# A change to a kernel

A Trainium2 kernel in Tile. Each change is traced through the code before it is run; then its result is given, and at the end why.

## The inputs

From the reference program:

~~~python
D_MODEL = 1024
BATCH = 1
SEQ = 256
DEPTH = 1
MEM_LEN = 256
DA_HEADS = 8
DA_DK = D_MODEL // (2 * DA_HEADS)
DA_DV = 2 * DA_DK
Q_BLOCK = 128
RET_HEADS = 4
RET_DV = D_MODEL // RET_HEADS
RET_DK = RET_DV // 2
RET_CHUNK = 128
MEM_HEADS = 4
MEM_DH = D_MODEL // MEM_HEADS
N_BRANCH = 3
BRANCH_W = D_MODEL
N_GROUPS = 4
EXPERTS_PER_GROUP = 4
N_EXPERTS = N_GROUPS * EXPERTS_PER_GROUP
EXPERT_TOPK = 2
D_FF_EXPERT = D_MODEL // 2
DEEPNORM_ALPHA = (2.0 * DEPTH) ** 0.25
DEEPNORM_BETA = (8.0 * DEPTH) ** -0.25
EPS = 1e-5
SPLIT_SIZES = (DA_HEADS * 2 * DA_DK, DA_HEADS * 2 * DA_DK, DA_HEADS * DA_DV,
               RET_HEADS * RET_DK, RET_HEADS * RET_DK, RET_HEADS * RET_DV, RET_HEADS * RET_DV,
               MEM_HEADS * MEM_DH, N_BRANCH * D_MODEL)
SPLIT_POINTS = tuple(int(v) for v in np.cumsum(SPLIT_SIZES)[:-1])
IN_WIDTH = int(sum(SPLIT_SIZES))
VALUE_SLOTS = (2, 5)
kernel_name = 'hybrid_diffattn_retention_memxattn_hmoe_deepnorm'
~~~

The reference program's inputs, by name, type and shape:

~~~text
x: float32 [1, 256, 1024]
mem: float32 [1, 256, 1024]
w_in: float32 [1, 1024, 10240]
b_gate: float32 [1, 3072]
w_mem_kv: float32 [1, 1024, 2048]
da_lambda: float32 [1, 4, 64]
da_norm_g: float32 [1, 128]
ret_gn_g: float32 [1, 1024]
ret_gn_b: float32 [1, 1024]
w_branch: float32 [1, 3, 1024, 1024]
w_o: float32 [1, 1024, 1024]
ln1_g: float32 [1, 1024]
ln1_b: float32 [1, 1024]
w_rg: float32 [1, 1024, 4]
b_rg: float32 [1, 4]
w_re: float32 [1, 1024, 16]
b_re: float32 [1, 16]
w1: float32 [1, 16, 1024, 512]
w3: float32 [1, 16, 1024, 512]
w2: float32 [1, 16, 512, 1024]
ln2_g: float32 [1, 1024]
ln2_b: float32 [1, 1024]
~~~

## The kernel

This version passes the check below. Parts that the changes do not touch are left out, as marked.

~~~python
import math
from contextlib import ExitStack
import concourse.bass as bass
import concourse.tile as tile
from concourse import mybir
from concourse._compat import with_exitstack
from concourse.masks import make_identity
F32 = mybir.dt.float32
F32R = mybir.dt.float32r
BF16 = mybir.dt.bfloat16
I32 = mybir.dt.int32
AF = mybir.ActivationFunctionType
OP = mybir.AluOpType
AX = mybir.AxisListType
PSUM = bass.MemoryType.PSUM
T, D = 256, 1024
KC = D // 128
NT = T // 128
ALPHA = 2.0 ** 0.25
EPS = 1e-5
LAM0 = 0.2
DA_H, RET_H, MEM_H = 8, 4, 4
NE = 16
FF = 512
SLOTS = 64
BIG = 1e30
RAW_BUFS = 6
HL_BUFS = 5
WARM = 40
PLAIN = (1, 3, 5, 7, 9, 11, 13)
FALLBACK = True
class Weights:
    def __init__(self, nc, pools, halves, plain=()):
        self.nc = nc
        self.raw_p, self.hl_p, self.region = pools
        self.halves = halves
        self.plain = set(plain)
        self.n = 2 * len(halves)
        self.raw, self.hl, self.where = {}, {}, {}
        self.loaded = 0
        self.ready = 0
        self.lent = set()
    def load(self, where=None, parts=1):
        if self.loaded == len(self.halves) or (where is not None and where not in self.lent):
            return
        i = self.loaded
        if where is None:
            t = self.raw_p.tile([128, 4, 512], F32, name="raw")
        else:
            t = self.region(where, [128, 4, 512], name="lraw")
        s = 4 // parts
        for k in range(0, 4, s):
            self.nc.sync.dma_start(t[:, k:k + s, :], self.halves[i][:, k:k + s, :])
        self.raw[i], self.where[i] = t, where
        self.loaded += 1
    def lend(self, where):
        self.lent.add(where)
        self.load(where)
    def take_back(self, where):
        self.lent.discard(where)
    def free(self, i):
        del self.raw[i]
        self.load(self.where[i])
    def view(self, j):
        return self.raw[j // 2][:, 2 * (j % 2):2 * (j % 2) + 2, :]
    def fill(self, limit):
        nc = self.nc
        while self.ready < self.n and len(self.hl) < limit and self.ready // 2 in self.raw:
            j = self.ready
            self.ready += 1
            if j // 2 in self.plain:
                continue
            r = self.view(j)
            hi = self.hl_p.tile([128, 2, 512], F32R, name="hi")
            lo = self.hl_p.tile([128, 2, 512], F32R, name="lo")
            nc.scalar.copy(hi, r)
            nc.vector.tensor_sub(lo, r, hi)
            self.hl[j] = (hi, lo)
            if j % 2 == 1:
                self.free(j // 2)
    def parts(self, j):
        return (self.view(j),) if j // 2 in self.plain else self.hl[j]
    def used(self, j):
        if j // 2 in self.plain:
            if j % 2 == 1:
                self.free(j // 2)
        else:
            del self.hl[j]
def half_views(w):
    v = w.rearrange("(k p) n -> p k n", p=128)
    n = v.shape[1]
    return [v[:, i:i + 4, :] for i in range(0, n, 4)]
# ... lines 93 to 112 left out
):
    nc = tc.nc
    ctx.enter_context(tc.manual_schedule())
    consts = ctx.enter_context(tc.tile_pool(name="consts", bufs=1))
    reg = ctx.enter_context(tc.tile_pool(name="reg", bufs=1))
    raw_p = ctx.enter_context(tc.tile_pool(name="rawp", bufs=RAW_BUFS))
    hl_p = ctx.enter_context(tc.tile_pool(name="hlp", bufs=HL_BUFS))
    work = ctx.enter_context(tc.tile_pool(name="work", bufs=2))
    tags = {"mp": ("wA", 3), "daz": ("wA", 3), "sig": ("wB", 3), "mpT": ("wB", 3), "daT": ("wC", 2), "dao": ("wC", 2),
            "daa": ("wD", 2)}
    def temp(shape, name, dt=F32):
        tag, bufs = tags[name]
        return work.tile(shape, dt, name=name, tag=tag, bufs=bufs)
    small = ctx.enter_context(tc.tile_pool(name="small", bufs=3))
    psum = ctx.enter_context(tc.tile_pool(name="psum", bufs=4, space=PSUM))
    def region(i, shape, dt=F32, name="r"):
        return reg.tile(shape, dt, name=f"{name}_{i}", tag=f"R{i}")
    def bank(tag, shape, bufs=4):
        t = psum.tile([128, 512], F32, name=tag, tag=tag, bufs=bufs)
        if shape is None:
            return t
        a, b = shape
        return t.rearrange("p (a b) -> p a b", a=a)
    win = w_in[0]
    wkv = w_mem_kv[0]
    wbr = w_branch[0]
    names, halves = [], []
    def block(w, c0):
        return half_views(w[:, c0:c0 + 512])
    def add(kind, g, src, c0):
        names.append((kind, g))
        halves.extend(block(src, c0))
# ... lines 145 to 167 left out
    def expert_halves(e):
        return (half_views(w1[0, e]), half_views(w3[0, e]), block(w2[0, e], 0) + block(w2[0, e], 512))
# ... lines 170 to 179 left out
    W = Weights(nc, (raw_p, hl_p, region), halves, plain)
    cols_t = consts.tile([128, 24 + 8 + 8 + 1 + 16], F32, name="cols_t")
    mraw = raw_p.tile([128, KC, T], F32, name="raw")
    mv_ = memT.rearrange("(k p) t -> p k t", p=128)
    nc.sync.dma_start(mraw[:, 0:2], mv_[:, 0:2])
    W.load(parts=2)
    for k in range(2, KC, 2):
        nc.sync.dma_start(mraw[:, k:k + 2], mv_[:, k:k + 2])
    W.load()
    xraw = raw_p.tile([128, KC, T], F32, name="raw")
    nc.sync.dma_start(xraw, xT.rearrange("(k p) t -> p k t", p=128))
    for _ in range(RAW_BUFS - 4):
        W.load()
    nc.scalar.dma_start(cols_t, cols)
    lam_t = temp([128, 4, 64], "daz")
    nc.scalar.dma_start(lam_t, bass.AP(tensor=da_lambda.tensor, offset=da_lambda.offset, ap=[[0, 128], [1, 256]]))
    br_t = consts.tile([128, 20], F32, name="br_t")
    nc.scalar.dma_start(br_t, bass.AP(tensor=b_r.tensor, offset=b_r.offset, ap=[[0, 128], [1, 20]]))
    def split_to(hi, lo, src, step):
        n = src.shape[1]
        for k in range(0, n, step):
            nc.scalar.copy(hi[:, k:k + step], src[:, k:k + step])
            nc.vector.tensor_sub(lo[:, k:k + step], src[:, k:k + step], hi[:, k:k + step])
    mh = region(2, [128, KC, T], F32R, "mh")
    ml = region(3, [128, KC, T], F32R, "ml")
    split_to(mh, ml, mraw, 2)
    xh = region(0, [128, KC, T], F32R, "xh")
    xl = region(1, [128, KC, T], F32R, "xl")
    ident = consts.tile([128, 128], F32, name="ident")
    make_identity(nc, ident)
    fold = consts.tile([128, 64], F32, name="fold")
    nc.gpsimd.tensor_add(fold, ident[:, 0:64], ident[:, 64:128])
    dist = consts.tile([128, 384], F32, name="dist")
    nc.gpsimd.iota(dist[:, 0:256], pattern=[[-1, 256]], base=128, channel_multiplier=1, allow_small_or_imprecise_dtypes=True)
    nc.gpsimd.affine_select(out=dist[:, 0:256], in_=dist[:, 0:256], pattern=[[-1, 256]], compare_op=OP.is_ge,
                            fill=BIG, base=128, channel_multiplier=1)
    nc.gpsimd.tensor_copy(dist[:, 256:384], dist[:, 128:256])
    rel = temp([128, 256], "daa")
    nc.gpsimd.iota(rel, pattern=[[1, 256]], base=0, channel_multiplier=-1, allow_small_or_imprecise_dtypes=True)
    nc.gpsimd.affine_select(out=rel, in_=rel, pattern=[[1, 256]], compare_op=OP.is_ge, fill=1e5, base=0,
                            channel_multiplier=-1)
    decay = reg.tile([128, RET_H, 256], F32, name="decay", tag="sel")
    for h in range(RET_H):
        nc.scalar.activation(decay[:, h, :], rel, AF.Exp, scale=math.log(1.0 - 2.0 ** (-5.0 - h)))
    before = consts.tile([128, 128], BF16, name="before")
    nc.gpsimd.memset(before, 1.0)
    nc.gpsimd.affine_select(out=before, in_=before, pattern=[[1, 128]], compare_op=OP.is_gt, fill=0.0, base=0,
                            channel_multiplier=-1)
    ones = consts.tile([128, 128], BF16, name="ones")
    nc.gpsimd.memset(ones, 1.0)
    lower = consts.tile([128, 4, 4], F32, name="lower")
    nc.gpsimd.memset(lower, 1.0)
    nc.gpsimd.affine_select(out=lower, in_=lower, pattern=[[1, 4], [-1, 4]], compare_op=OP.is_gt, fill=0.0, base=0,
                            channel_multiplier=0)
    mhalf = consts.tile([128, 2], F32, name="mhalf")
    nc.gpsimd.memset(mhalf, -0.5)
    slot1 = consts.tile([128, SLOTS], F32, name="slot1")
    nc.gpsimd.iota(slot1, pattern=[[1, SLOTS]], base=1, channel_multiplier=0, allow_small_or_imprecise_dtypes=True)
    lprod = temp([128, 2, 64], "daT")
    nc.vector.tensor_mul(lprod, lam_t[:, 0:4:2, :], lam_t[:, 1:4:2, :])
    lsum = small.tile([128, 2], F32, name="lsum", bufs=1)
    nc.vector.reduce_sum(lsum, lprod, axis=AX.X)
    lexp = small.tile([128, 2], F32, name="lexp", bufs=1)
    nc.scalar.activation(lexp, lsum, AF.Exp)
    neglam = consts.tile([128, 1], F32, name="neglam")
    nc.vector.tensor_sub(neglam, lexp[:, 1:2], lexp[:, 0:1])
    nc.vector.tensor_scalar(neglam, neglam, -LAM0, None, op0=OP.add)
    W.fill(2)
    split_to(xh, xl, xraw, 2)
    del mraw, xraw
    W.load()
    W.load()
    W.fill(HL_BUFS)
    mm = {}
    def stationary(j, first, hi, lo, ah, al, k0):
        if first:
            mm[j // 4] = [bank("mm", (2, 256)) for _ in range(2)]
        for kk in range(2):
            k = k0 + kk
            for c in range(4):
                p = mm[j // 4][c // 2][:, c % 2, :]
                cs = slice(c * 128, c * 128 + 128)
                for i, (w, a) in enumerate(((hi, ah), (hi, al), (lo, ah))):
                    nc.tensor.matmul(p, w[:, kk, cs], a[:, k, :], start=(k == 0 and i == 0 and c % 2 == 0),
                                     stop=(k == KC - 1 and i == 2), skip_group_check=True)
    def moving(j, first, hi, lo, ah, al, k0):
        if first:
            mm[j // 4] = [bank("mm", None) for _ in range(2)]
        for kk in range(2):
            k = k0 + kk
            for t in range(NT):
                p = mm[j // 4][t]
                ts = slice(t * 128, t * 128 + 128)
                for i, (w, a) in enumerate(((hi, ah), (lo, ah), (hi, al))):
                    nc.tensor.matmul(p, a[:, k, ts], w[:, kk, :], start=(k == 0 and i == 0),
                                     stop=(k == KC - 1 and i == 2))
    R = {}
    R["mk"] = region(4, [128, KC, T], name="mk")
    R["mq"] = region(6, [128, KC, T], name="mq")
    R["mv"] = region(5, [128, NT, D], name="mv")
    def copy_out(dst, src, scale, eng):
        if eng == 0:
            nc.scalar.activation(dst, src, AF.Copy, scale=scale)
        elif scale == 1.0:
            nc.vector.tensor_copy(dst, src)
        else:
            nc.vector.tensor_scalar(dst, src, scale, None, op0=OP.mult)
    def evac_T(key, g, banks, scale):
        for i, p in enumerate(banks):
            c = 4 * g + 2 * i
            copy_out(R[key][:, c:c + 2, :], p, scale, i)
    def evac_rows(key, g, banks):
        for t, p in enumerate(banks):
            copy_out(R[key][:, t, 512 * g:512 * g + 512], p, 1.0, t)
    def evac(kind, g, banks):
        if kind in ("mk", "rq", "dk"):
# ... lines 296 to 302 left out
        elif kind in ("mv", "dv", "rv"):
# ... lines 304 to 310 left out
                nc.vector.tensor_mul(R["yr"][:, c:c + 2, :], s, R["yr"][:, c:c + 2, :])
# ... lines 312 to 319 left out
        elif kind[0] == "b":
            n = int(kind[1])
            for i, p in enumerate(banks):
# ... lines 323 to 329 left out
                if n == 1:
                    nc.scalar.copy(R["oh"][:, c, :], R["merged"][:, c, :])
                    nc.vector.tensor_sub(R["ol"][:, c, :], R["merged"][:, c, :], R["oh"][:, c, :])
    side = {}
    def at(slot, f, *a):
        side.setdefault(slot, []).append((f, a))
    def rsqrt_eps(dst, src, scale=1.0):
        nc.vector.tensor_scalar(dst, src, scale, EPS, op0=OP.mult, op1=OP.add)
        nc.gpsimd.tensor_tensor(dst, dst, mhalf[:, 0:dst.shape[1]], op=OP.pow)
    M = {}
    def mem_scores(h, t):
        if t == 0:
            M[h, "s"] = bank("sd", (2, 256))
        for i in range(2):
            nc.tensor.matmul(M[h, "s"][:, t, :], R["mq"][:, 2 * h + i, t * 128:t * 128 + 128],
                             R["mk"][:, 2 * h + i, :], start=(i == 0), stop=(i == 1))
    def mem_softmax(h):
        s = M.pop((h, "s"))
        st = small.tile([128, 4, 2], F32, name="mst")
        nc.vector.reduce_max(st[:, 0, :], s, axis=AX.X)
        nc.vector.tensor_scalar(st[:, 1, :], st[:, 0, :], -1.0, None, op0=OP.mult)
        p = temp([128, 2, 256], "mp")
        for t in range(NT):
            nc.scalar.activation(p[:, t, :], s[:, t, :], AF.Exp, bias=st[:, 1, t:t + 1], accum_out=st[:, 2, t:t + 1])
        nc.vector.reciprocal(st[:, 3, :], st[:, 2, :])
        for t in range(NT):
            nc.vector.tensor_scalar(p[:, t, :], p[:, t, :], st[:, 3, t:t + 1], None, op0=OP.mult)
        M[h, "p"] = p
    def mem_transpose(h):
        p = M.pop((h, "p"))
        b = bank("sd", (2, 256))
        for m in range(2):
            for t in range(NT):
                nc.tensor.transpose(b[:, m, t * 128:t * 128 + 128], p[:, t, m * 128:m * 128 + 128], ident)
        pT = temp([128, 2, 256], "mpT")
        nc.scalar.copy(pT, b)
        M[h, "pT"] = pT
    def mem_av(h, e):
        if e == 0:
            M[h, "y"] = bank("sd", (2, 256))
        for m in range(2):
            c = 256 * h + 128 * e
            nc.tensor.matmul(M[h, "y"][:, e, :], R["mv"][:, m, c:c + 128], M[h, "pT"][:, m, :],
                             start=(m == 0), stop=(m == 1))
        if e == 1:
            y = M.pop((h, "y"))
            if h == 0:
                R["ym"] = region(7, [128, KC, T], name="ym")
            nc.vector.tensor_copy(R["ym"][:, 2 * h:2 * h + 2, :], y)
    A = {}
    slopes = [2.0 ** (-8.0 * (h + 1.0) / DA_H) for h in range(DA_H)]
    def da_scores(h):
        s = [bank("sd", None) for _ in range(2)]
        for c in range(2):
            ps = slice(64 * c, 64 * c + 64)
            nc.tensor.matmul(s[c][:, 0:256], R["dq"][ps, h, 128:256], R["dk"][ps, h, :], start=True, stop=True)
        for c in range(2):
            ps = slice(64 * c, 64 * c + 64)
            nc.tensor.matmul(s[c][:, 256:384], R["dq"][ps, h, 0:128], R["dk"][ps, h, 0:128], start=True, stop=True)
        z = temp([128, 2, 384], "daz")
        for c in range(2):
            nc.vector.scalar_tensor_tensor(z[:, c, :], dist, -slopes[h], s[c][:, 0:384], op0=OP.mult, op1=OP.add)
        A[h, "z"] = z
    def da_softmax(h):
        z = A[h, "z"]
        st = small.tile([128, 4, 4], F32, name="dst")
        nc.vector.reduce_max(st[:, 0, 0:2], z[:, :, 0:256], axis=AX.X)
        nc.vector.reduce_max(st[:, 0, 2:4], z[:, :, 256:384], axis=AX.X)
        nc.vector.tensor_scalar(st[:, 1, :], st[:, 0, :], -1.0, None, op0=OP.mult)
        for i in range(4):
            ks = slice(0, 256) if i < 2 else slice(256, 384)
            nc.scalar.activation(z[:, i % 2, ks], z[:, i % 2, ks], AF.Exp, bias=st[:, 1, i:i + 1],
                                 accum_out=st[:, 2, i:i + 1])
        A[h, "st"] = st
    def da_combine(h):
        z, st = A.pop((h, "z")), A.pop((h, "st"))
        nc.vector.reciprocal(st[:, 3, :], st[:, 2, :])
        nc.vector.tensor_scalar(st[:, 0, 0:4:2], st[:, 3, 1:4:2], neglam, None, op0=OP.mult)
        a = temp([128, 384], "daa")
        for t, ks in ((0, slice(0, 256)), (1, slice(256, 384))):
            nc.vector.tensor_scalar(a[:, ks], z[:, 1, ks], st[:, 0, 2 * t:2 * t + 1], None, op0=OP.mult)
            nc.vector.scalar_tensor_tensor(a[:, ks], z[:, 0, ks], st[:, 3, 2 * t:2 * t + 1], a[:, ks],
                                           op0=OP.mult, op1=OP.add)
        A[h, "a"] = a
    def da_transpose(h):
        a = A.pop((h, "a"))
        b = bank("sd", None)
        for i in range(3):
            nc.tensor.transpose(b[:, i * 128:i * 128 + 128], a[:, i * 128:i * 128 + 128], ident)
        aT = temp([128, 384], "daT")
        nc.scalar.copy(aT, b[:, 0:384])
        A[h, "aT"] = aT
    def da_av(h):
        aT = A.pop((h, "aT"))
        vs = slice(128 * h, 128 * h + 128)
        b = bank("sd", None)
        nc.tensor.matmul(b[:, 0:128], aT[:, 256:384], R["dv"][:, 0, vs], start=True, stop=True)
        for m in range(2):
            nc.tensor.matmul(b[:, 128:256], aT[:, 128 * m:128 * m + 128], R["dv"][:, m, vs], start=(m == 0),
                             stop=(m == 1))
        st = small.tile([128, 2], F32, name="dss")
        o = temp([128, 2, 128], "dao")
        for t in range(NT):
            nc.scalar.activation(o[:, t, :], b[:, 128 * t:128 * t + 128], AF.Square, accum_out=st[:, t:t + 1])
        rs = small.tile([128, 2], F32, name="drs")
        rsqrt_eps(rs, st, 1.0 / 128)
        for t in range(NT):
            nc.vector.tensor_scalar(o[:, t, :], b[:, 128 * t:128 * t + 128], rs[:, t:t + 1], None, op0=OP.mult)
        A[h, "o"] = o
    def da_out(h):
        o = A.pop((h, "o"))
        b = bank("sd", None)
        for t in range(NT):
            nc.tensor.transpose(b[:, 128 * t:128 * t + 128], o[:, t, :], ident)
        if h == 0:
            R["yd"] = region(6, [128, KC, T], name="yd")
        nc.vector.tensor_scalar(R["yd"][:, h, :], b[:, 0:256], cols_t[:, 40:41], 1.0 - LAM0, op0=OP.mult, op1=OP.mult)
    G = {}
    def ret_scores(h):
        b = bank("sd", None)
        nc.tensor.matmul(b[:, 0:256], R["rk"][:, h, 0:128], R["rq"][:, h, :], start=True, stop=True)
        nc.tensor.matmul(b[:, 256:384], R["rk"][:, h, 128:256], R["rq"][:, h, 128:256], start=True, stop=True)
        s = temp([128, 384], "daa")
        nc.vector.tensor_mul(s[:, 0:256], b[:, 0:256], decay[:, h, :])
        nc.vector.tensor_mul(s[:, 256:384], b[:, 256:384], decay[:, h, 0:128])
        G[h, "s"] = s
    def ret_av(h):
        s = G.pop((h, "s"))
        vs = slice(256 * h, 256 * h + 256)
        b = bank("sd", (2, 256))
        nc.tensor.matmul(b[:, 0, :], s[:, 0:128], R["rv"][:, 0, vs], start=True, stop=True)
        nc.tensor.matmul(b[:, 1, :], s[:, 128:256], R["rv"][:, 0, vs], start=True, stop=False)
        nc.tensor.matmul(b[:, 1, :], s[:, 256:384], R["rv"][:, 1, vs], start=False, stop=True)
        o = temp([128, 2, 256], "mp")
        for t in range(NT):
            bs = small.tile([128, 6], F32, name="bns")
            mv = small.tile([128, 2], F32, name="bnm")
            rs = small.tile([128, 1], F32, name="bnr")
            nc.vector.bn_stats(bs, b[:, t, :])
            nc.vector.bn_aggr(mv, bs)
            rsqrt_eps(rs, mv[:, 1:2])
            nc.vector.tensor_scalar(o[:, t, :], b[:, t, :], mv[:, 0:1], rs, op0=OP.subtract, op1=OP.mult)
        G[h, "o"] = o
    def ret_out(h):
        o = G.pop((h, "o"))
        b = bank("sd", (2, 256))
        for e in range(2):
            for t in range(NT):
                nc.tensor.transpose(b[:, e, t * 128:t * 128 + 128], o[:, t, e * 128:e * 128 + 128], ident)
        if h == 0:
            R["yr"] = region(7, [128, KC, T], name="yr")
        for e in range(2):
            c = 2 * h + e
            nc.scalar.activation(R["yr"][:, c, :], b[:, e, :], AF.Identity, scale=cols_t[:, 24 + c:25 + c],
                                 bias=cols_t[:, 32 + c:33 + c])
    def late_loads():
        R["xt"] = region(5, [128, NT, D], name="xt")
        nc.gpsimd.dma_start(R["xt"], x[0].rearrange("(t p) d -> p t d", p=128))
        R["ln1"] = region(4, [128, 2, D], name="ln1")
        nc.gpsimd.dma_start(R["ln1"], bass.AP(tensor=ln.tensor, offset=ln.offset, ap=[[0, 128], [1, 2 * D]]))
        R["wr"] = temp([128, KC, 20], "daa")
        nc.gpsimd.dma_start(R["wr"], w_r.rearrange("(k p) n -> p k n", p=128))
    wrg = consts.tile([128, KC, 2, 20], F32, name="wrg")
    wsum = consts.tile([128, 2, 20], F32, name="wsum")
    def router_consts():
        for n in range(2):
            c = 41 + 8 * n
            nc.vector.tensor_mul(wrg[:, :, n, :], R["wr"], cols_t[:, c:c + 8, None].to_broadcast([128, KC, 20]))
        b = bank("sd", None)
        onesf = temp([128, 128], "daT")
        nc.gpsimd.memset(onesf, 1.0)
        for k in range(KC):
            nc.tensor.matmul(b[:, 0:40], onesf, wrg[:, k].rearrange("p a n -> p (a n)"), start=(k == 0),
                             stop=(k == KC - 1))
        nc.vector.tensor_copy(wsum, b[:, 0:40].rearrange("p (a n) -> p a n", a=2))
        nc.vector.tensor_add(wsum[:, 1, :], wsum[:, 1, :], br_t)
    slot = {}
    for gi, (kind, g) in enumerate(names):
        slot[kind, g] = 4 * gi
    def done(kind, g):
        return slot[kind, g] + 4
    for h in range(MEM_H):
        s = done("mv", 0) + 4 * h if h < 2 else done("mv", 1) + 4 * (h - 2)
        at(s, mem_scores, h, 0)
        at(s + 1, mem_scores, h, 1)
        at(s + 1, mem_softmax, h)
        at(s + 4, mem_transpose, h)
        at(s + 6, mem_av, h, 0)
        at(s + 7, mem_av, h, 1)
    for h in range(DA_H):
        s = done("dv", 0) + 3 * h if h < 4 else done("dv", 1) + 3 * (h - 4)
        at(s, da_scores, h)
        at(s + 1, da_softmax, h)
        at(s + 2, da_combine, h)
        at(s + 4, da_transpose, h)
        at(s + 6, da_av, h)
        at(s + 9, da_out, h)
    for h in range(RET_H):
        s = done("rv", 1) + 2 + 3 * h
        at(s, ret_scores, h)
        at(s + 2, ret_av, h)
        at(s + 5, ret_out, h)
    at(slot["b0", 0], late_loads)
    at(slot["g1", 0], router_consts)
    def split_y(key):
        R["fh"] = region(8, [128, KC, T], F32R, name="fh")
        R["fl"] = region(9, [128, KC, T], F32R, name="fl")
        src = R[key]
        for k in range(0, KC, 2):
            nc.scalar.copy(R["fh"][:, k:k + 2, :], src[:, k:k + 2, :])
            nc.vector.tensor_sub(R["fl"][:, k:k + 2, :], src[:, k:k + 2, :], R["fh"][:, k:k + 2, :])
    def start_group(kind, g):
        if g:
            return
        if kind == "dq":
            R["dq"] = region(2, [128, KC, T], name="dq")
            R["dk"] = region(3, [128, KC, T], name="dk")
            R["dv"] = region(8, [128, NT, D], name="dv")
        elif kind == "rq":
            t = region(4, [128, KC, T], name="rqk")
            R["rq"], R["rk"] = t[:, 0:4, :], t[:, 4:8, :]
        elif kind == "rv":
            R["rv"] = region(5, [128, NT, D], name="rv")
        elif kind == "b2":
            R["merged"] = region(3, [128, KC, T], name="merged")
        elif kind == "b1":
            R["oh"] = region(0, [128, KC, T], F32R, "oh")
            R["ol"] = region(1, [128, KC, T], F32R, "ol")
    def pre_group(kind, g):
        if g:
            return
        if kind == "b2":
            split_y("ym")
        elif kind == "b0":
            split_y("yd")
        elif kind == "b1":
            split_y("yr")
    nproj = 4 * len(names)
    for j in range(nproj):
        kind, g = names[j // 4]
        first = j % 4 == 0
        if first:
            start_group(kind, g)
        hi, lo = W.parts(j)
        if kind[0] == "m" and kind != "mq":
            ah, al = mh, ml
        elif kind[0] == "b":
            ah, al = R["fh"], R["fl"]
        else:
            ah, al = xh, xl
        f = moving if kind in ("mv", "dv", "rv") else stationary
        f(j, first, hi, lo, ah, al, 2 * (j % 4))
        W.used(j)
        if j % 4 == 3:
            evac(kind, g, mm.pop(j // 4))
        W.fill(HL_BUFS)
        for fn, a in side.pop(j, []):
            fn(*a)
        if j % 4 == 2 and j + 2 < nproj:
            pre_group(*names[j // 4 + 1])
    assert not side
    xt, ln1 = R["xt"], R["ln1"]
    z = [[bank("mm", None) for _ in range(2)] for _ in range(NT)]
    x1 = region(6, [128, NT, D], name="x1")
    x1h = region(8, [128, NT, D], F32R, "x1h")
    x1l = region(9, [128, NT, D], F32R, "x1l")
    preT = region(2, [128, KC, T], name="preT")
    L = small.tile([128, NT, 20], F32, name="L", bufs=1)
    def wo_mm(i, t):
        hi, lo = W.parts(nproj + i)
        hf = (i // 2) % 2
        for kk in range(2):
            k = 4 * (i // 4) + 2 * (i % 2) + kk
            ts = slice(t * 128, t * 128 + 128)
            for n, (w, a) in enumerate(((hi, R["oh"]), (lo, R["oh"]), (hi, R["ol"]))):
                nc.tensor.matmul(z[t][hf], a[:, k, ts], w[:, kk, :], start=(k == 0 and n == 0),
                                 stop=(k == KC - 1 and n == 2))
    def ln_sum(tmp, add, res):
        st = small.tile([128, 2, 6], F32, name="lnst")
        mv = small.tile([128, 2], F32, name="lnmv")
        rs = small.tile([128, 1], F32, name="lnrs")
        for h in range(2):
            hs = slice(512 * h, 512 * h + 512)
            nc.vector.scalar_tensor_tensor(tmp[:, hs], res[:, hs], ALPHA, add[h], op0=OP.mult, op1=OP.add)
            nc.vector.bn_stats(st[:, h, :], tmp[:, hs])
        nc.vector.bn_aggr(mv, st)
        rsqrt_eps(rs, mv[:, 1:2])
        return mv, rs
    def ln_scale(dst, tmp, gb, mv, rs):
        for h in range(2):
            hs = slice(512 * h, 512 * h + 512)
            nc.vector.scalar_tensor_tensor(dst[:, hs], tmp[:, hs], mv[:, 0:1], gb[:, 0, hs], op0=OP.subtract,
                                           op1=OP.mult)
        for h in range(2):
            hs = slice(512 * h, 512 * h + 512)
            nc.vector.scalar_tensor_tensor(dst[:, hs], dst[:, hs], rs, gb[:, 1, hs], op0=OP.mult, op1=OP.add)
    def raw_logits(t):
        lb = bank("sd", None)
        for h in range(2):
            b = bank("sd", (4, 128))
            for i in range(4):
                k = 4 * h + i
                nc.tensor.transpose(b[:, i, :], xt[:, t, k * 128:k * 128 + 128], ident)
            nc.scalar.copy(preT[:, 4 * h:4 * h + 4, t * 128:t * 128 + 128], b)
            for k in range(4 * h, 4 * h + 4):
                nc.tensor.matmul(lb[:, 0:20], preT[:, k, t * 128:t * 128 + 128], wrg[:, k, 0, :], start=(k == 0),
                                 stop=(k == KC - 1))
        return lb
    def logits(t, lb, mv, rs):
        nrs = small.tile([128, 1], F32, name="nrs")
        nc.vector.tensor_scalar(nrs, rs, -1.0, None, op0=OP.mult)
        q = small.tile([128, 20], F32, name="lq")
        nc.vector.scalar_tensor_tensor(q, wsum[:, 0, :], mv[:, 0:1], lb[:, 0:20], op0=OP.mult, op1=OP.subtract)
        nc.vector.scalar_tensor_tensor(L[:, t, :], q, nrs, wsum[:, 1, :], op0=OP.mult, op1=OP.add)
    def warm(n):
        wp = bank("sd", None)
        for i in range(n):
            nc.tensor.matmul(wp[:, 0:128], ones, ones, start=True, stop=True)
    warm_t = small.tile([128, 1], F32, name="warm_t", bufs=1)
    nc.scalar.activation(warm_t, cols_t[:, 0:1], AF.Exp)
    for i in range(4):
        for t in range(NT):
            wo_mm(i, t)
        W.used(nproj + i)
        W.fill(HL_BUFS)
    W.lend(7)
    for i in range(4, 8):
        wo_mm(i, 0)
    s0 = ln_sum(xt[:, 0], z[0], xt[:, 0])
    for i in range(4, 8):
        wo_mm(i, 1)
        W.used(nproj + i)
    l0 = raw_logits(0)
    ln_scale(x1[:, 0], xt[:, 0], ln1, *s0)
    logits(0, l0, *s0)
    s1 = ln_sum(xt[:, 1], z[1], xt[:, 1])
    l1 = raw_logits(1)
    warm(WARM)
    nc.scalar.copy(x1h[:, 0], x1[:, 0])
    nc.gpsimd.tensor_sub(x1l[:, 0], x1[:, 0], x1h[:, 0])
    ln_scale(x1[:, 1], xt[:, 1], ln1, *s1)
    logits(1, l1, *s1)
    nc.scalar.copy(x1h[:, 1], x1[:, 1])
    def st_tile(shape, name, dt=F32):
        return small.tile(shape, dt, name=name, bufs=1)
    Lg = L.rearrange("p t (g i) -> p (t g) i", i=4)
    vi = Lg[:, :, :, None].to_broadcast([128, 10, 4, 4])
    vj = Lg[:, :, None, :].to_broadcast([128, 10, 4, 4])
    gt = st_tile([128, 10, 4, 4], "gt")
    eq = st_tile([128, 10, 4, 4], "eq")
    nc.vector.tensor_tensor(eq, vj, vi, op=OP.is_equal)
    nc.vector.tensor_tensor(gt, vj, vi, op=OP.is_gt)
    nc.vector.tensor_mul(eq, eq, lower[:, None, :, :].to_broadcast([128, 10, 4, 4]))
    nc.vector.tensor_add(gt, gt, eq)
    rank = st_tile([128, NT, 5, 4], "rank")
    nc.vector.reduce_sum(rank.rearrange("p t g i -> p (t g) i"), gt, axis=AX.X)
    goh = st_tile([128, NT, 4], "goh")
    nc.vector.tensor_scalar(goh, rank[:, :, 0, :], 0.0, None, op0=OP.is_equal)
    Am = st_tile([128, NT, 4, 4], "Am", BF16)
    for t in range(NT):
        nc.vector.scalar_tensor_tensor(Am[:, t], rank[:, t, 1:5, :], 2.0, goh[:, t, :, None].to_broadcast([128, 4, 4]),
                                       op0=OP.is_lt, op1=OP.mult)
    Af = Am.rearrange("p t g e -> p t (g e)")
    pb = bank("sd", None)
# ... lines 694 to 698 left out
    place = consts.tile([128, NT, NE], F32, name="place")
    nc.vector.scalar_tensor_tensor(place, pb[:, 0:32].rearrange("p (t e) -> p t e", t=NT), 1.0, Af, op0=OP.add,
                                   op1=OP.mult)
    counts = consts.tile([128, NE + 1], I32, name="counts")
    Cw = consts.tile([128, NT, NE], F32, name="Cw")
# ... lines 704 to 714 left out
        of = o.rearrange("p n t g e -> p n t (g e)")
# ... lines 716 to 738 left out
    B = {}
    def batch_select(key, entries):
        s = reg.tile([128, NT, 4, 2, SLOTS], F32R, name="sel", tag="sel")
# ... lines 742 to 746 left out
        else:
            for i, (e, base) in enumerate(entries):
                q = small.tile([128, NT], F32, name="plc")
# ... lines 750 to 754 left out
    def batch_gather(key, i):
# ... lines 756 to 759 left out
        k0, part = 2 * (i // 2), i % 2
        src = x1l if part else x1h
        s = B[key, "S"]
        b = bank("sd", (2, 256))
        for kk in range(2):
            k = k0 + kk
            for t in range(NT):
                nc.tensor.matmul(b[:, kk, :], src[:, t, k * 128:k * 128 + 128], s[:, t, :, 0, :], start=(t == 0),
                                 stop=(t == 1))
        v = b.rearrange("p k (e s) -> p k e s", e=4)
        for n in range(2):
            nc.scalar.copy(B[key, "xg", n][:, k0:k0 + 2, :, part, :], v[:, :, 2 * n:2 * n + 2, :])
    st_ring = region(5, [128, 8, T], F32R, "st")
    def batch_dup(key):
        for t in range(NT):
            nc.gpsimd.tensor_copy(B[key, "S"][:, t, :, 1, :], B[key, "S"][:, t, :, 0, :])
    def batch_back(key, i, e):
        s = B[key, "S"].bitcast(F32).rearrange("p t e a s -> p t e (a s)")
        b = bank("sd", None)
        for t in range(NT):
            nc.tensor.transpose(b[:, t * 128:t * 128 + 128], s[:, t, i, :], ident)
        for t in range(NT):
            nc.tensor.matmul(b[:, 256:257], s[:, t, i, :], Cw[:, t, e:e + 1], start=(t == 0), stop=(t == 1))
        B[key, "ST", i] = st_ring[:, 4 * (key % 2) + i, :]
        nc.scalar.copy(B[key, "ST", i], b[:, 0:256])
        c = small.tile([128, 1], F32, name="cslot", bufs=8)
        nc.vector.tensor_copy(c, b[:, 256:257])
        B[key, "c", i] = c
    acc = []
    started = [False]
    E = {"ny": 0}
    def up(wq, j0, key, i, name, extra=None):
        p = bank("sd", None)
        for q in range(4):
            hi, lo = wq.parts(j0 + q)
            for kk in range(2):
                k = 2 * q + kk
                a = B[key, "xg", i // 2][:, k, i % 2].rearrange("p a s -> p (a s)")
                for n, w in enumerate((hi, lo)):
                    nc.tensor.matmul(p, a, w[:, kk, :], start=(k == 0 and n == 0), stop=(k == KC - 1 and n == 1))
            wq.used(j0 + q)
            if q == 3:
# ... lines 802 to 807 left out
    def fold_T(p, r, n):
        for f in range(4):
            nc.tensor.matmul(p[:, n, f * SLOTS:f * SLOTS + SLOTS], r[:, f * 128:f * 128 + 128], fold, start=True,
                             stop=True)
    def act_h(p, plain):
        sh = temp([128, 256], "dao")
        nc.scalar.activation(sh, p[:, 0, :], AF.Silu)
        hm = temp([128, 4, SLOTS], "daa")
        nc.vector.tensor_mul(hm, sh.rearrange("p (f s) -> p f s", f=4), p[:, 1, :].rearrange("p (f s) -> p f s", f=4))
        if plain:
            return hm
        hh = temp([128, 4, 2, SLOTS], "sig", F32R)
        nc.scalar.copy(hh[:, :, 0, :], hm)
        nc.vector.tensor_sub(hh[:, :, 1, :], hm, hh[:, :, 0, :])
        return hh
    def down(wq, j0, hh, c, plain, extra=None):
# ... lines 824 to 845 left out
        return y, rows
    def scatter(y, rows, st, halves=(0, 1)):
        if not acc:
            acc.extend([[bank("mm", None) for _ in range(2)] for _ in range(NT)])
        for h in halves:
            for t in range(NT):
                for n in range(2):
                    nc.tensor.matmul(acc[t][h], st[0:rows, t * 128:t * 128 + 128], y[0:rows, h, n, :],
                                     start=(not started[0] and n == 0), stop=True, skip_group_check=True)
    late = {}
    def when(e, s, f, *a):
        late.setdefault(12 * e + s, []).append((f, a))
# ... lines 858 to 866 left out
    def pieces(e, s0):
        def f(q):
            for fn, a in late.pop(12 * e + s0 + q, []):
                fn(*a)
        return f
# ... lines 872 to 933 left out
def kernel(**inputs):
# ... lines 935 to 950 left out
    for name, a in feeds.items():
        a = np.ascontiguousarray(a)
        arrays[f"in_{name}_dram"] = a
        args.append(nc.dram_tensor(f"in_{name}_dram", a.shape, mybir.dt.from_np(a.dtype), kind="ExternalInput").ap())
    args.append(nc.dram_tensor("out_0_dram", (1, T, D), F32, kind="ExternalOutput").ap())
# ... lines 956 to 960 left out
~~~

## The check

Each version is built for the chip and then run in the instruction-level simulator with its race detector on. The run must end, and the outputs must be finite and agree with the reference within bounds. A version can fail by a data race, a semaphore race, a deadlock, NaN or inf, wrong values, a read of memory that it has not written, or a refusal by the build. The simulator fills memory that was never written with NaN and refuses most reads of bytes that still belong to an earlier tile. Tile gives a tile its slot at its first write; tiles of one tag take their slots in the order in which the code first writes them, while other ready work may be reordered; a deadlock over slots is found when the kernel is built.

## Change 1, to the kernel above

~~~diff
--- before.py
+++ after.py
@@ -24,7 +24,7 @@
 FF = 512
 SLOTS = 64
 BIG = 1e30
-RAW_BUFS = 6
+RAW_BUFS = 7
 HL_BUFS = 5
 WARM = 40
 PLAIN = (1, 3, 5, 7, 9, 11, 13)
@@ -123,7 +123,7 @@
     def temp(shape, name, dt=F32):
         tag, bufs = tags[name]
         return work.tile(shape, dt, name=name, tag=tag, bufs=bufs)
-    small = ctx.enter_context(tc.tile_pool(name="small", bufs=3))
+    small = ctx.enter_context(tc.tile_pool(name="small", bufs=2))
     psum = ctx.enter_context(tc.tile_pool(name="psum", bufs=4, space=PSUM))
     def region(i, shape, dt=F32, name="r"):
         return reg.tile(shape, dt, name=f"{name}_{i}", tag=f"R{i}")
@@ -185,7 +185,7 @@
     W.load(parts=2)
     for k in range(2, KC, 2):
         nc.sync.dma_start(mraw[:, k:k + 2], mv_[:, k:k + 2])
-    W.load()
+    W.load(parts=2)
     xraw = raw_p.tile([128, KC, T], F32, name="raw")
     nc.sync.dma_start(xraw, xT.rearrange("(k p) t -> p k t", p=128))
     for _ in range(RAW_BUFS - 4):
@@ -200,16 +200,29 @@
         for k in range(0, n, step):
             nc.scalar.copy(hi[:, k:k + step], src[:, k:k + step])
             nc.vector.tensor_sub(lo[:, k:k + step], src[:, k:k + step], hi[:, k:k + step])
+    junk = consts.tile([128, 128], F32, name="junk")
+    nc.gpsimd.memset(junk, 1.0)
+    nc.scalar.activation(junk[:, 0:1], junk[:, 0:1], AF.Exp)
     mh = region(2, [128, KC, T], F32R, "mh")
     ml = region(3, [128, KC, T], F32R, "ml")
-    split_to(mh, ml, mraw, 2)
+    split_to(mh[:, 0:2], ml[:, 0:2], mraw[:, 0:2], 2)
+    W.fill(1)
+    split_to(mh[:, 2:4], ml[:, 2:4], mraw[:, 2:4], 2)
+    W.fill(2)
+    split_to(mh[:, 4:8], ml[:, 4:8], mraw[:, 4:8], 2)
+    W.fill(4)
     xh = region(0, [128, KC, T], F32R, "xh")
     xl = region(1, [128, KC, T], F32R, "xl")
+    split_to(xh, xl, xraw, 2)
+    del mraw, xraw
+    W.load()
+    W.load()
+    W.fill(HL_BUFS)
     ident = consts.tile([128, 128], F32, name="ident")
     make_identity(nc, ident)
     fold = consts.tile([128, 64], F32, name="fold")
     nc.gpsimd.tensor_add(fold, ident[:, 0:64], ident[:, 64:128])
-    dist = consts.tile([128, 384], F32, name="dist")
+    dist = reg.tile([128, 384], F32, name="dist", tag="dist")
     nc.gpsimd.iota(dist[:, 0:256], pattern=[[-1, 256]], base=128, channel_multiplier=1, allow_small_or_imprecise_dtypes=True)
     nc.gpsimd.affine_select(out=dist[:, 0:256], in_=dist[:, 0:256], pattern=[[-1, 256]], compare_op=OP.is_ge,
                             fill=BIG, base=128, channel_multiplier=1)
@@ -244,12 +257,6 @@
     neglam = consts.tile([128, 1], F32, name="neglam")
     nc.vector.tensor_sub(neglam, lexp[:, 1:2], lexp[:, 0:1])
     nc.vector.tensor_scalar(neglam, neglam, -LAM0, None, op0=OP.add)
-    W.fill(2)
-    split_to(xh, xl, xraw, 2)
-    del mraw, xraw
-    W.load()
-    W.load()
-    W.fill(HL_BUFS)
     mm = {}
     def stationary(j, first, hi, lo, ah, al, k0):
         if first:
@@ -343,18 +350,21 @@
         for i in range(2):
             nc.tensor.matmul(M[h, "s"][:, t, :], R["mq"][:, 2 * h + i, t * 128:t * 128 + 128],
                              R["mk"][:, 2 * h + i, :], start=(i == 0), stop=(i == 1))
-    def mem_softmax(h):
-        s = M.pop((h, "s"))
-        st = small.tile([128, 4, 2], F32, name="mst")
+    def mem_max(h):
+        s = M[h, "s"]
+        st = M[h, "st"] = small.tile([128, 4, 2], F32, name="mst")
         nc.vector.reduce_max(st[:, 0, :], s, axis=AX.X)
         nc.vector.tensor_scalar(st[:, 1, :], st[:, 0, :], -1.0, None, op0=OP.mult)
-        p = temp([128, 2, 256], "mp")
+    def mem_exp(h):
+        s, st = M.pop((h, "s")), M[h, "st"]
+        p = M[h, "p"] = temp([128, 2, 256], "mp")
         for t in range(NT):
             nc.scalar.activation(p[:, t, :], s[:, t, :], AF.Exp, bias=st[:, 1, t:t + 1], accum_out=st[:, 2, t:t + 1])
+    def mem_norm(h):
+        p, st = M[h, "p"], M.pop((h, "st"))
         nc.vector.reciprocal(st[:, 3, :], st[:, 2, :])
         for t in range(NT):
             nc.vector.tensor_scalar(p[:, t, :], p[:, t, :], st[:, 3, t:t + 1], None, op0=OP.mult)
-        M[h, "p"] = p
     def mem_transpose(h):
         p = M.pop((h, "p"))
         b = bank("sd", (2, 256))
@@ -390,17 +400,18 @@
         for c in range(2):
             nc.vector.scalar_tensor_tensor(z[:, c, :], dist, -slopes[h], s[c][:, 0:384], op0=OP.mult, op1=OP.add)
         A[h, "z"] = z
-    def da_softmax(h):
+    def da_max(h):
         z = A[h, "z"]
-        st = small.tile([128, 4, 4], F32, name="dst")
+        st = A[h, "st"] = small.tile([128, 4, 4], F32, name="dst")
         nc.vector.reduce_max(st[:, 0, 0:2], z[:, :, 0:256], axis=AX.X)
         nc.vector.reduce_max(st[:, 0, 2:4], z[:, :, 256:384], axis=AX.X)
         nc.vector.tensor_scalar(st[:, 1, :], st[:, 0, :], -1.0, None, op0=OP.mult)
+    def da_exp(h):
+        z, st = A[h, "z"], A[h, "st"]
         for i in range(4):
             ks = slice(0, 256) if i < 2 else slice(256, 384)
             nc.scalar.activation(z[:, i % 2, ks], z[:, i % 2, ks], AF.Exp, bias=st[:, 1, i:i + 1],
                                  accum_out=st[:, 2, i:i + 1])
-        A[h, "st"] = st
     def da_combine(h):
         z, st = A.pop((h, "z")), A.pop((h, "st"))
         nc.vector.reciprocal(st[:, 3, :], st[:, 2, :])
@@ -428,14 +439,17 @@
             nc.tensor.matmul(b[:, 128:256], aT[:, 128 * m:128 * m + 128], R["dv"][:, m, vs], start=(m == 0),
                              stop=(m == 1))
         st = small.tile([128, 2], F32, name="dss")
-        o = temp([128, 2, 128], "dao")
-        for t in range(NT):
-            nc.scalar.activation(o[:, t, :], b[:, 128 * t:128 * t + 128], AF.Square, accum_out=st[:, t:t + 1])
-        rs = small.tile([128, 2], F32, name="drs")
-        rsqrt_eps(rs, st, 1.0 / 128)
+        for t in range(NT):
+            nc.scalar.activation(junk, b[:, 128 * t:128 * t + 128], AF.Square, accum_out=st[:, t:t + 1])
+        A[h, "av"], A[h, "ss"] = b, st
+    def da_rms(h):
+        rs = A[h, "rs"] = small.tile([128, 2], F32, name="drs")
+        rsqrt_eps(rs, A.pop((h, "ss")), 1.0 / 128)
+    def da_scale(h):
+        b, rs = A.pop((h, "av")), A.pop((h, "rs"))
+        o = A[h, "o"] = temp([128, 2, 128], "dao")
         for t in range(NT):
             nc.vector.tensor_scalar(o[:, t, :], b[:, 128 * t:128 * t + 128], rs[:, t:t + 1], None, op0=OP.mult)
-        A[h, "o"] = o
     def da_out(h):
         o = A.pop((h, "o"))
         b = bank("sd", None)
@@ -460,16 +474,20 @@
         nc.tensor.matmul(b[:, 0, :], s[:, 0:128], R["rv"][:, 0, vs], start=True, stop=True)
         nc.tensor.matmul(b[:, 1, :], s[:, 128:256], R["rv"][:, 0, vs], start=True, stop=False)
         nc.tensor.matmul(b[:, 1, :], s[:, 256:384], R["rv"][:, 1, vs], start=False, stop=True)
-        o = temp([128, 2, 256], "mp")
+        mv = G[h, "mv"] = small.tile([128, 2, 2], F32, name="bnm")
+        rs = G[h, "rs"] = small.tile([128, 2], F32, name="bnr")
         for t in range(NT):
             bs = small.tile([128, 6], F32, name="bns")
-            mv = small.tile([128, 2], F32, name="bnm")
-            rs = small.tile([128, 1], F32, name="bnr")
             nc.vector.bn_stats(bs, b[:, t, :])
-            nc.vector.bn_aggr(mv, bs)
-            rsqrt_eps(rs, mv[:, 1:2])
-            nc.vector.tensor_scalar(o[:, t, :], b[:, t, :], mv[:, 0:1], rs, op0=OP.subtract, op1=OP.mult)
-        G[h, "o"] = o
+            nc.vector.bn_aggr(mv[:, t, :], bs)
+        rsqrt_eps(rs, mv[:, :, 1])
+        G[h, "av"] = b
+    def ret_norm(h):
+        b, mv, rs = G.pop((h, "av")), G.pop((h, "mv")), G.pop((h, "rs"))
+        o = G[h, "o"] = temp([128, 2, 256], "mp")
+        for t in range(NT):
+            nc.vector.tensor_scalar(o[:, t, :], b[:, t, :], mv[:, t, 0:1], rs[:, t:t + 1], op0=OP.subtract,
+                                    op1=OP.mult)
     def ret_out(h):
         o = G.pop((h, "o"))
         b = bank("sd", (2, 256))
@@ -489,17 +507,17 @@
         nc.gpsimd.dma_start(R["ln1"], bass.AP(tensor=ln.tensor, offset=ln.offset, ap=[[0, 128], [1, 2 * D]]))
         R["wr"] = temp([128, KC, 20], "daa")
         nc.gpsimd.dma_start(R["wr"], w_r.rearrange("(k p) n -> p k n", p=128))
-    wrg = consts.tile([128, KC, 2, 20], F32, name="wrg")
     wsum = consts.tile([128, 2, 20], F32, name="wsum")
-    def router_consts():
+    def router_scale():
+        wrg = R["wrg"] = reg.tile([128, KC, 2, 20], F32, name="wrg", tag="dist")
         for n in range(2):
             c = 41 + 8 * n
             nc.vector.tensor_mul(wrg[:, :, n, :], R["wr"], cols_t[:, c:c + 8, None].to_broadcast([128, KC, 20]))
+    def router_sums():
         b = bank("sd", None)
-        onesf = temp([128, 128], "daT")
-        nc.gpsimd.memset(onesf, 1.0)
+        nc.gpsimd.memset(junk, 1.0)
         for k in range(KC):
-            nc.tensor.matmul(b[:, 0:40], onesf, wrg[:, k].rearrange("p a n -> p (a n)"), start=(k == 0),
+            nc.tensor.matmul(b[:, 0:40], junk, R["wrg"][:, k].rearrange("p a n -> p (a n)"), start=(k == 0),
                              stop=(k == KC - 1))
         nc.vector.tensor_copy(wsum, b[:, 0:40].rearrange("p (a n) -> p a n", a=2))
         nc.vector.tensor_add(wsum[:, 1, :], wsum[:, 1, :], br_t)
@@ -512,32 +530,33 @@
         s = done("mv", 0) + 4 * h if h < 2 else done("mv", 1) + 4 * (h - 2)
         at(s, mem_scores, h, 0)
         at(s + 1, mem_scores, h, 1)
-        at(s + 1, mem_softmax, h)
+        at(s + 1, mem_max, h)
+        at(s + 2, mem_exp, h)
+        at(s + 3, mem_norm, h)
         at(s + 4, mem_transpose, h)
-        at(s + 6, mem_av, h, 0)
-        at(s + 7, mem_av, h, 1)
+        at(s + 5, mem_av, h, 0)
+        at(s + 6, mem_av, h, 1)
     for h in range(DA_H):
         s = done("dv", 0) + 3 * h if h < 4 else done("dv", 1) + 3 * (h - 4)
-        at(s, da_scores, h)
-        at(s + 1, da_softmax, h)
-        at(s + 2, da_combine, h)
-        at(s + 4, da_transpose, h)
-        at(s + 6, da_av, h)
-        at(s + 9, da_out, h)
+        for d, f in enumerate((da_scores, da_max, da_exp, da_combine, da_transpose, da_av, da_rms, da_scale, da_out)):
+            at(s + d, f, h)
     for h in range(RET_H):
         s = done("rv", 1) + 2 + 3 * h
-        at(s, ret_scores, h)
-        at(s + 2, ret_av, h)
-        at(s + 5, ret_out, h)
+        for d, f in enumerate((ret_scores, ret_av, ret_norm, ret_out)):
+            at(s + d, f, h)
     at(slot["b0", 0], late_loads)
-    at(slot["g1", 0], router_consts)
-    def split_y(key):
-        R["fh"] = region(8, [128, KC, T], F32R, name="fh")
-        R["fl"] = region(9, [128, KC, T], F32R, name="fl")
+    at(slot["g1", 0], router_scale)
+    at(slot["g1", 0] + 2, router_sums)
+    def split_y(key, k):
+        if k == 0:
+            R["fh"] = region(8, [128, KC, T], F32R, name="fh")
+            R["fl"] = region(9, [128, KC, T], F32R, name="fl")
         src = R[key]
-        for k in range(0, KC, 2):
-            nc.scalar.copy(R["fh"][:, k:k + 2, :], src[:, k:k + 2, :])
-            nc.vector.tensor_sub(R["fl"][:, k:k + 2, :], src[:, k:k + 2, :], R["fh"][:, k:k + 2, :])
+        nc.scalar.copy(R["fh"][:, k:k + 2, :], src[:, k:k + 2, :])
+        nc.vector.tensor_sub(R["fl"][:, k:k + 2, :], src[:, k:k + 2, :], R["fh"][:, k:k + 2, :])
+    for key, b in (("ym", "b2"), ("yd", "b0"), ("yr", "b1")):
+        for i in range(4):
+            at(slot[b, 0] - 7 + i, split_y, key, 2 * i)
     def start_group(kind, g):
         if g:
             return
@@ -555,15 +574,6 @@
         elif kind == "b1":
             R["oh"] = region(0, [128, KC, T], F32R, "oh")
             R["ol"] = region(1, [128, KC, T], F32R, "ol")
-    def pre_group(kind, g):
-        if g:
-            return
-        if kind == "b2":
-            split_y("ym")
-        elif kind == "b0":
-            split_y("yd")
-        elif kind == "b1":
-            split_y("yr")
     nproj = 4 * len(names)
     for j in range(nproj):
         kind, g = names[j // 4]
@@ -585,10 +595,8 @@
         W.fill(HL_BUFS)
         for fn, a in side.pop(j, []):
             fn(*a)
-        if j % 4 == 2 and j + 2 < nproj:
-            pre_group(*names[j // 4 + 1])
     assert not side
-    xt, ln1 = R["xt"], R["ln1"]
+    xt, ln1, wrg = R["xt"], R["ln1"], R["wrg"]
     z = [[bank("mm", None) for _ in range(2)] for _ in range(NT)]
     x1 = region(6, [128, NT, D], name="x1")
     x1h = region(8, [128, NT, D], F32R, "x1h")
@@ -645,14 +653,15 @@
         wp = bank("sd", None)
         for i in range(n):
             nc.tensor.matmul(wp[:, 0:128], ones, ones, start=True, stop=True)
-    warm_t = small.tile([128, 1], F32, name="warm_t", bufs=1)
-    nc.scalar.activation(warm_t, cols_t[:, 0:1], AF.Exp)
+    nc.scalar.activation(junk[:, 0:1], cols_t[:, 0:1], AF.Exp)
     for i in range(4):
         for t in range(NT):
             wo_mm(i, t)
         W.used(nproj + i)
         W.fill(HL_BUFS)
     W.lend(7)
+    W.lend(3)
+    W.take_back(3)
     for i in range(4, 8):
         wo_mm(i, 0)
     s0 = ln_sum(xt[:, 0], z[0], xt[:, 0])
@@ -661,8 +670,8 @@
         W.used(nproj + i)
     l0 = raw_logits(0)
     ln_scale(x1[:, 0], xt[:, 0], ln1, *s0)
+    s1 = ln_sum(xt[:, 1], z[1], xt[:, 1])
     logits(0, l0, *s0)
-    s1 = ln_sum(xt[:, 1], z[1], xt[:, 1])
     l1 = raw_logits(1)
     warm(WARM)
     nc.scalar.copy(x1h[:, 0], x1[:, 0])
@@ -675,8 +684,8 @@
     Lg = L.rearrange("p t (g i) -> p (t g) i", i=4)
     vi = Lg[:, :, :, None].to_broadcast([128, 10, 4, 4])
     vj = Lg[:, :, None, :].to_broadcast([128, 10, 4, 4])
-    gt = st_tile([128, 10, 4, 4], "gt")
-    eq = st_tile([128, 10, 4, 4], "eq")
+    gt = temp([128, 10, 4, 4], "daT")
+    eq = temp([128, 10, 4, 4], "daa")
     nc.vector.tensor_tensor(eq, vj, vi, op=OP.is_equal)
     nc.vector.tensor_tensor(gt, vj, vi, op=OP.is_gt)
     nc.vector.tensor_mul(eq, eq, lower[:, None, :, :].to_broadcast([128, 10, 4, 4]))
@@ -769,6 +778,7 @@
         v = b.rearrange("p k (e s) -> p k e s", e=4)
         for n in range(2):
             nc.scalar.copy(B[key, "xg", n][:, k0:k0 + 2, :, part, :], v[:, :, 2 * n:2 * n + 2, :])
+    c_ring = st_tile([128, 8], "cring")
     st_ring = region(5, [128, 8, T], F32R, "st")
     def batch_dup(key):
         for t in range(NT):
@@ -782,9 +792,9 @@
             nc.tensor.matmul(b[:, 256:257], s[:, t, i, :], Cw[:, t, e:e + 1], start=(t == 0), stop=(t == 1))
         B[key, "ST", i] = st_ring[:, 4 * (key % 2) + i, :]
         nc.scalar.copy(B[key, "ST", i], b[:, 0:256])
-        c = small.tile([128, 1], F32, name="cslot", bufs=8)
-        nc.vector.tensor_copy(c, b[:, 256:257])
-        B[key, "c", i] = c
+        n = 4 * (key % 2) + i
+        B[key, "c", i] = c_ring[:, n:n + 1]
+        nc.vector.tensor_copy(B[key, "c", i], b[:, 256:257])
     acc = []
     started = [False]
     E = {"ny": 0}
~~~

### Trace

1. The hunks in order.
- `RAW_BUFS` 6 to 7: one more 8 KiB slot under `raw`. `small` goes from 3 slots per tag to 2.
- The second `W.load` is cut into two DMAs.
- New `junk` in `consts`; the `mh`/`ml` split is interleaved with `W.fill`; the `xh`/`xl` split moves ahead of the constants. `dist` moves to `reg`, tag `dist`.
- `mem_softmax` becomes `mem_max`/`mem_exp`/`mem_norm`; `da_softmax` and `da_av` are cut up; `ret_av` gains `ret_norm`.
- `wrg` takes the tag `dist`; `router_consts` becomes `router_scale`/`router_sums`; `onesf` becomes `junk`.
- Side slots are renumbered; `split_y` runs in four pieces at `slot[b, 0] - 7 + i`; `pre_group` is removed.
- `warm_t` is removed; `W.lend(3)`, `W.take_back(3)` added; `s1` before `logits(0, ...)`.
- `gt`, `eq` move to `work`; `cslot` becomes `c_ring`.

2. Raw slots at the start. Is there ever an eighth live raw tile? First writes in code order: `mraw`, half 0, half 1, `xraw`, then `RAW_BUFS - 4` = 3 loads (halves 2 to 4): seven tiles. `W.fill(1)` converts j=0. `W.fill(2)` converts j=1 and calls `free(0)`, which loads half 5; half 0's last reads (`nc.scalar.copy(hi, r)` and the subtraction) are already written. `W.fill(4)` converts j=2, 3 and loads half 6 after half 1's last reads. After `split_to(xh, xl, xraw, 2)` two loads take the two slots then left free by `mraw`, `xraw` and the converted halves. Live: halves 2 to 8, seven. Could half 5's DMA instead wait on `mraw`? It would then stall only the sync queue; the `mraw` splits need DMAs issued earlier, so no cycle forms. `hl` holds 0..3, then j=4: five pairs in five slots.

3. Moved splits. `split_to(mh[:, 4:8], ml[:, 4:8], mraw[:, 4:8], 2)` runs k=0, 2 over a 4-deep view, so all eight columns get written by 2+2+4. `del mraw, xraw` comes after the last use, and `ident` is first needed only by the side work. Order is sound.

4. `junk`. It is memset by GpSimd, then `activation(junk[:, 0:1], junk[:, 0:1], AF.Exp)` reads written bytes. `da_av` dumps squares there, and nothing reads those. Does `router_sums` see ones? `nc.gpsimd.memset(junk, 1.0)` directly precedes its matmuls and overwrites all 128 columns; the later `Exp` into column 0 follows the matmuls and Tile tracks that write after read. `AF.Square` with `accum_out` still sums the bank in fp32.

5. `small` with two slots. `mst` lives from s+1 to s+3 with heads four apart; even if heads 1 and 2 coincide, two are live. `dst` lives s+1 to s+3. Should `dv` 0 and 1 be adjacent, starts are 0, 3, 4, 6, 7, 9, 10, 13: head 2's `da_max` in slot 7 needs head 1's `da_combine`, in slot 6; head 5's in slot 8 needs head 4's, in slot 7. `dss` and `drs` live one slot each. `lnmv`/`lnrs`: `s0` and `s1` are now both live when `logits(0, ...)` runs, exactly two, with no third `ln_sum` before.

6. PSUM tag `sd`, four banks. The `da_av` bank is now held until `da_scale`, two slots later. In the adjacent case, slot 9 has head 1's bank live, two score banks that die inside `da_scores`, then head 4's bank. No point needs more than two held plus two transient. `ret_av` holds one for one slot; `mem_scores` one for two slots. Bank sharing between engines remains ordered through the tile accesses.

7. `work` tags. `daz` lives s to s+3, at most two or three of `wA`'s three slots; `daT` (s+4 to s+5), `dao` (s+7 to s+8) and the retention `mp` (s+2 to s+3) live shorter than before. `gt` and `eq` need 640 bytes inside 1536-byte slots; `wr` in `wD` was last read in `router_scale`. No wait on a later reader appears.

8. `dist` and `wrg` share one 1536-byte slot. `wrg` needs 8·2·20·4 = 1280 bytes and is first written at `slot["g1", 0]`, after the last `da_scores`. `router_sums` follows two slots on, and `wrg` is bound from `R["wrg"]` before `raw_logits` uses it.

9. `split_y` earlier by five slots. Does any source or destination still lie in use? The filling of `names` is left out. The old printed slots bound it: `yr` takes R7 from `ym` at done("rv",1)+7, so the old split at b2−2 had to come first, giving b2 ≤ done("rv",1)+8. Two groups of g2 between `rv` and b2 give b2 = done("rv",1)+8. The new numbers are b2−7..b2−4 = done+1..done+4, with `ret_out` of head 0 at done+5. They fit by one slot. R8 holds `dv` until the last `da_av`, done("dv",1)+14; with `rq`, `rk`, `rv`, `rv` between, the split begins at done("dv",1)+17. For b0 and b1, the seven slots before fall in an eight-slot gate pair, provided one precedes each; then no earlier branch matmul picks up the replaced `R["fh"]`. The order itself is unseen, yet the new offsets are consistent with it.

10. Retention shapes. `bn_aggr(mv[:, t, :], bs)` fills two columns per t; `mv[:, :, 1]` is [128, 2], matching `rs` and `mhalf[:, 0:2]`. Scalars `mv[:, t, 0:1]` and `rs[:, t:t + 1]` are both fp32 [128, 1], which meets the same-dtype rule for two pointer scalars in the Trainium skill's VectorE page.

11. Space per partition, in bytes. R0..R9 81920, `sel` 4096, `raw` 57344, `hl` 40960, `work` 9216+6144+3072+3072 = 21504: 205824. `dist` 1536: 207360. Printed constants rounded to 32 bytes, about 3040: 210400. Two-slot `small` tags about 1088, single ones about 512: near 212000. The Trainium skill's SBUF page gives about 208 KiB usable, 212992. Roughly 1 KB remains for routing tiles in left-out lines, such as `o`. Tight; the sum cannot be finished.

12. `W.lend(3)`. The load writes `lraw_3` into R3, whose tile `merged` was last read by the b1 evacuation, already issued. `take_back(3)` removes 3, so `free` later calls `load(3)` and returns. With seven raw tiles and R7 ahead, this half is about the third of expert 1. A later `region(3, ...)` must be first written after that half's last read, or a slot cycle arises. `batch_gather` and the expert loop are left out; x1, x1h, x1l, `st_ring` and R7 leave R0..R4 for the rest. A one-shot loan suits a region needed only from the second batch. Not decided by printed lines.

13. `c_ring`: column `4 * (key % 2) + i`, the index `st_ring` already uses, so a column is rewritten in the same `batch_back` as its neighbour in `st_ring`. Written by `tensor_copy` before use.

14. Weighing. No printed line gives a fault. The riskiest new access is the R3 loan, closed on the printed side by `W.take_back(3)` together with the guard `where not in self.lent`; next are the space total and the one-slot margin of `split_y`. The forecast is that the version passes, a slot deadlock or lack of space being the likeliest alternatives.

Verdict before the run: it passes the check (chance of passing: 75 in 100).

### Result

The version passed the check.

## Why change 1 passed

A near version deadlocked:

~~~text
DeadlockException: Deadlock detected!
Tile yr_7_2536 (needed by I-2537, InstActivation from kernel.py::501) is waiting for a slot of tag 'R7' of pool 'reg' (bufs=1); all of that tag's slots are held by ym_7_758.
Tile raw_2573 (needed by I-2574, InstDMACopy from kernel.py::53) is waiting for a slot of tag 'raw' (without tag= or offset=, a tile's tag is its name) of pool 'rawp' (bufs=7); all of that tag's slots are held by raw_2097, raw_2165, raw_2231, raw_2284, raw_2348, raw_2413, raw_2498.
If the tiles on a line above must be live at the same time, raise bufs= for their tag or give some of them another tag.
  line 974, in kernel: with tile.TileContext(nc) as tc:
~~~

From that version to this one:

~~~diff
--- before.py
+++ after.py
@@ -548,11 +548,14 @@
     at(slot["g1", 0], router_scale)
     at(slot["g1", 0] + 2, router_sums)
-    def split_y(key):
-        R["fh"] = region(8, [128, KC, T], F32R, name="fh")
-        R["fl"] = region(9, [128, KC, T], F32R, name="fl")
+    def split_y(key, k):
+        if k == 0:
+            R["fh"] = region(8, [128, KC, T], F32R, name="fh")
+            R["fl"] = region(9, [128, KC, T], F32R, name="fl")
         src = R[key]
-        for k in range(0, KC, 2):
-            nc.scalar.copy(R["fh"][:, k:k + 2, :], src[:, k:k + 2, :])
-            nc.vector.tensor_sub(R["fl"][:, k:k + 2, :], src[:, k:k + 2, :], R["fh"][:, k:k + 2, :])
+        nc.scalar.copy(R["fh"][:, k:k + 2, :], src[:, k:k + 2, :])
+        nc.vector.tensor_sub(R["fl"][:, k:k + 2, :], src[:, k:k + 2, :], R["fh"][:, k:k + 2, :])
+    for key, b in (("ym", "b2"), ("yd", "b0"), ("yr", "b1")):
+        for i in range(4):
+            at(slot[b, 0] - 7 + i, split_y, key, 2 * i)
     def start_group(kind, g):
         if g:
@@ -572,13 +575,4 @@
             R["oh"] = region(0, [128, KC, T], F32R, "oh")
             R["ol"] = region(1, [128, KC, T], F32R, "ol")
-    def pre_group(kind, g):
-        if g:
-            return
-        if kind == "b2":
-            split_y("ym")
-        elif kind == "b0":
-            split_y("yd")
-        elif kind == "b1":
-            split_y("yr")
     nproj = 4 * len(names)
     for j in range(nproj):
@@ -602,6 +596,4 @@
         for fn, a in side.pop(j, []):
             fn(*a)
-        if j % 4 == 2 and j + 2 < nproj:
-            pre_group(*names[j // 4 + 1])
     assert not side
     xt, ln1, wrg = R["xt"], R["ln1"], R["wrg"]
~~~

The tight place is region R7, one slot shared by `ym` and `yr`. `yr` is first written by `ret_out` of head 0. This change moves that from `at(s + 5, ret_out, h)` to offset 3: from done("rv",1)+7 to done("rv",1)+5.

In the near version `split_y("ym")` still ran from `pre_group`, at `j % 4 == 2`, two slots before b2. The message shows the result: `yr_7_2536` waits for R7, held by `ym_7_758`. The `ym` reads that would release it are written later, and their `nc.scalar.copy` stands behind the waiting activation on ScalarE. The raw slots held on the second line are likely a consequence: weight use stops behind the same block.

The passing version keeps the order with `at(slot[b, 0] - 7 + i, split_y, key, 2 * i)`. The group order is left out, but the runs fix where b2 stands. The kernel before the change passed, so b2−2 came before done+7. The near version deadlocked, so b2−2 was not before done+5. Slots are multiples of four, so b2 = done+8. The four pieces run at done+1 to done+4, one slot ahead of `yr`.

The rule comes from the message and the code: where `tc.manual_schedule()` fixes the order and the next tile's first write would hold up the engine that those reads need, a one-slot tag's last reads must be written before that first write.

On a chip. No chip run of this version is shown, and a pass in the simulator leaves that open.

The trace in hindsight. Step 9 decided it: it found the R7 hand-over and the one-slot margin; its b2 = done+8 used a guessed group order; the two runs confirm that value, not the order.

Step 3 is false: "`ident` is first needed only by the side work". `fold` reads it at once in `nc.gpsimd.tensor_add(fold, ident[:, 0:64], ident[:, 64:128])`; `make_identity` still precedes that.

Steps 8, 9 and 12 rested on left-out lines: the group order, the b0 and b1 gates, and the loan's "about the third of expert 1". Step 11's printed total of 212000 bytes recounts correctly. The pass settles the space doubt and the slot-cycle doubt over R3 for this build.

To carry over. When a schedule change under `tc.manual_schedule()` moves the first write of a tile in a one-slot tag earlier, check that every read of the tag's previous tile that needs the engine which this write would hold up is written before it; if they are not, move those reads too, or raise `bufs=` or use another tag.
